# A change to a kernel

A Trainium2 kernel in Tile. Each change is traced through the code before it is run; then its result is given, and at the end why.

## The reference

~~~python
import math
import jax, jax.numpy as jnp
from jax import lax
import numpy as np
D_MODEL = 1024
BATCH = 1
SEQ = 512
DEPTH = 2
DEC_BATCH = 1
DEC_SEQ = 1024
PAST_LEN = 128
N_HEADS = 8
N_KV_HEADS = 2
HEAD_DIM = 64
ATT_WIDTH = N_HEADS * HEAD_DIM
KV_WIDTH = N_KV_HEADS * HEAD_DIM
WINDOW = 128
BLOCK = 128
ROPE_DIM = HEAD_DIM // 4
ROPE_THETA = 500000.0
F_GROUPS = 4
F_GROUP_DIM = 128
F_WIDTH = F_GROUPS * F_GROUP_DIM
PLE_DIM = 256
EPS = 1e-6
SPLITS = [ATT_WIDTH, KV_WIDTH, KV_WIDTH, ATT_WIDTH, F_WIDTH, F_WIDTH, D_MODEL, D_MODEL]
IN_WIDTH = sum(SPLITS)
SPLIT_IDX = list(np.cumsum(SPLITS)[:-1])
kernel_name = "hybrid_window_gqa_fnet_gated_encoder"
def rmsnorm(x, g):
    xf = x.astype(jnp.float32)
    y = xf * lax.rsqrt(jnp.mean(xf * xf, axis=-1, keepdims=True) + EPS)
    return (y * g.astype(jnp.float32)).astype(x.dtype)
def partial_rope(x, pos):
    half = ROPE_DIM // 2
    inv_freq = ROPE_THETA ** (-jnp.arange(0, ROPE_DIM, 2, dtype=jnp.float32) / ROPE_DIM)
    ang = pos.astype(jnp.float32)[:, None] * inv_freq[None, :]
    cos = jnp.cos(ang)[None, :, None, :].astype(x.dtype)
    sin = jnp.sin(ang)[None, :, None, :].astype(x.dtype)
    x1 = x[..., :half]
    x2 = x[..., half:ROPE_DIM]
    return jnp.concatenate([x1 * cos - x2 * sin, x2 * cos + x1 * sin, x[..., ROPE_DIM:]], axis=-1)
def band_attention(q, k, v, sink):
    B, S = q.shape[0], q.shape[1]
    nb = S // BLOCK
    R = N_HEADS // N_KV_HEADS
    qb = q.reshape(B, nb, BLOCK, N_KV_HEADS, R, HEAD_DIM)
    pad = ((0, 0), (BLOCK, BLOCK), (0, 0), (0, 0))
    kp = jnp.pad(k, pad).reshape(B, nb + 2, BLOCK, N_KV_HEADS, HEAD_DIM)
    vp = jnp.pad(v, pad).reshape(B, nb + 2, BLOCK, N_KV_HEADS, HEAD_DIM)
    kw = jnp.concatenate([kp[:, :-2], kp[:, 1:-1], kp[:, 2:]], axis=2)
    vw = jnp.concatenate([vp[:, :-2], vp[:, 1:-1], vp[:, 2:]], axis=2)
    s = jnp.einsum('bnqgrd,bnkgd->bngrqk', qb, kw).astype(jnp.float32) * (1.0 / math.sqrt(HEAD_DIM))
    qi = jnp.arange(BLOCK)[:, None]
    ki = jnp.arange(3 * BLOCK)[None, :]
    rel = ki - BLOCK - qi
    jpos = jnp.arange(nb)[:, None, None] * BLOCK + (ki - BLOCK)[None]
    valid = (jnp.abs(rel)[None] <= WINDOW) & (jpos >= 0) & (jpos < S)
    s = jnp.where(valid[None, :, None, None], s, -1e30)
    sk = sink.astype(jnp.float32).reshape(N_KV_HEADS, R)[None, None, :, :, None, None]
    m = jnp.maximum(jnp.max(s, axis=-1, keepdims=True), sk)
    e = jnp.exp(s - m)
    pr = (e / (jnp.sum(e, axis=-1, keepdims=True) + jnp.exp(sk - m))).astype(v.dtype)
    o = jnp.einsum('bngrqk,bnkgd->bnqgrd', pr, vw)
    return o.reshape(B, S, ATT_WIDTH)
def fourier_mix(u, w_fmix):
    B, S = u.shape[0], u.shape[1]
    ug = u.reshape(B, S, F_GROUPS, F_GROUP_DIM).astype(jnp.float32)
    f = jnp.real(jnp.fft.fft2(ug, axes=(1, 3), norm='ortho')).astype(u.dtype)
    y = jnp.einsum('bsgc,gcd->bsgd', f, w_fmix)
    return y.reshape(B, S, F_WIDTH)
def trunk(x, p, ln1, w_in, sink, w_fmix, w_ao, w_fo, w_out, w_pe, ln_pg, w_pg, ln_f):
    B, S, _ = x.shape
    pos = jnp.arange(S)
    h = x
    for i in range(DEPTH):
        hn = rmsnorm(h, ln1[i])
        z = hn @ w_in[i]
        q, k, v, ga, uf, gf, mga, mgf = jnp.split(z, SPLIT_IDX, axis=-1)
        q = partial_rope(q.reshape(B, S, N_HEADS, HEAD_DIM), pos)
        k = partial_rope(k.reshape(B, S, N_KV_HEADS, HEAD_DIM), pos)
        v = v.reshape(B, S, N_KV_HEADS, HEAD_DIM)
        a = band_attention(q, k, v, sink[i]) * jax.nn.silu(ga)
        f = fourier_mix(uf, w_fmix[i]) * jax.nn.silu(gf)
        merged = jax.nn.sigmoid(mga) * (a @ w_ao[i]) + jax.nn.sigmoid(mgf) * (f @ w_fo[i])
        h = h + merged @ w_out[i]
        gate = jax.nn.sigmoid(rmsnorm(h, ln_pg[i]) @ w_pg[i])
        h = h + (p[i].astype(h.dtype) @ w_pe[i]) * gate
    return rmsnorm(h, ln_f)
def setup_inputs(seed: int = 0) -> dict:
    key = jax.random.key(seed)
    ks = jax.random.split(key, 16)
    f32 = jnp.float32
    nrm = lambda k, shape, scale: jax.random.normal(k, shape, f32) * scale
    return {
        "x_prompt": nrm(ks[0], (BATCH, SEQ, D_MODEL), 1.0),
        "x_sample": nrm(ks[1], (DEC_BATCH, DEC_SEQ, D_MODEL), 1.0),
        "p_prompt": nrm(ks[2], (DEPTH, BATCH, SEQ, PLE_DIM), 1.0),
        "p_sample": nrm(ks[3], (DEPTH, DEC_BATCH, DEC_SEQ, PLE_DIM), 1.0),
        "ln1": 1.0 + nrm(ks[4], (DEPTH, D_MODEL), 0.01),
        "w_in": nrm(ks[5], (DEPTH, D_MODEL, IN_WIDTH), D_MODEL ** -0.5),
        "sink": nrm(ks[6], (DEPTH, N_HEADS), 0.5),
        "w_fmix": nrm(ks[7], (DEPTH, F_GROUPS, F_GROUP_DIM, F_GROUP_DIM), F_GROUP_DIM ** -0.5),
        "w_ao": nrm(ks[8], (DEPTH, ATT_WIDTH, D_MODEL), ATT_WIDTH ** -0.5),
        "w_fo": nrm(ks[9], (DEPTH, F_WIDTH, D_MODEL), F_WIDTH ** -0.5),
        "w_out": nrm(ks[10], (DEPTH, D_MODEL, D_MODEL), 0.5 * D_MODEL ** -0.5),
        "w_pe": nrm(ks[11], (DEPTH, PLE_DIM, D_MODEL), 0.5 * PLE_DIM ** -0.5),
        "ln_pg": 1.0 + nrm(ks[12], (DEPTH, D_MODEL), 0.01),
        "w_pg": nrm(ks[13], (DEPTH, D_MODEL, D_MODEL), D_MODEL ** -0.5),
        "ln_f": 1.0 + nrm(ks[14], (D_MODEL,), 0.01),
    }
def reference(x_prompt, x_sample, p_prompt, p_sample, ln1, w_in, sink, w_fmix, w_ao, w_fo,
              w_out, w_pe, ln_pg, w_pg, ln_f):
    y_prompt = trunk(x_prompt, p_prompt, ln1, w_in, sink, w_fmix, w_ao, w_fo, w_out, w_pe, ln_pg, w_pg, ln_f)
    y_sample = trunk(x_sample, p_sample, ln1, w_in, sink, w_fmix, w_ao, w_fo, w_out, w_pe, ln_pg, w_pg, ln_f)
    return (y_prompt, y_sample)
_drawn_inputs = setup_inputs
def setup_inputs(seed=0):
    import zlib
    import numpy as np
    out = dict(_drawn_inputs(seed))
    spreads = {}
    factors = {'ln1': 8.0, 'sink': 8.0, 'ln_pg': 8.0, 'ln_f': 5.745}
    for name, (base, spread) in spreads.items():
        noise = np.random.default_rng([zlib.crc32(name.encode()), seed]).standard_normal(out[name].shape)
        drawn = base * np.exp(spread * noise) if base else spread * noise
        out[name] = __import__('jax').numpy.asarray(drawn.astype(out[name].dtype))
    for name, factor in factors.items():
        out[name] = (out[name] * factor).astype(out[name].dtype)
    return out
~~~

## The kernel

This version passes the check below. Parts that the changes do not touch are left out, as marked.

~~~python
import math
from contextlib import ExitStack
import numpy as np
import concourse.bass as bass
import concourse.tile as tile
from concourse import mybir
from concourse._compat import with_exitstack
F32 = mybir.dt.float32
F32R = mybir.dt.float32r
I32 = mybir.dt.int32
AF = mybir.ActivationFunctionType
ALU = mybir.AluOpType
PSUM = bass.MemoryType.PSUM
DRAM = bass.MemoryType.DRAM
P = 128
D = 1024
KD = D // P
DEPTH = 2
T = 512
SEQS = ((0, 512, (0,)), (1, 1024, (1, 2)))
CHUNK_SEQ = (0, 1, 1)
CHUNK_POS = (0, 0, 512)
NCH = 3
EPS = 1e-6
# ... lines 25 to 33 stand in the diff
    nc = tc.nc
    V, S, G, PE, SY = nc.vector, nc.scalar, nc.gpsimd, nc.tensor, nc.sync
    cpool = ctx.enter_context(tc.tile_pool(name="const", bufs=1))
    sb = ctx.enter_context(tc.tile_pool(name="sb", bufs=1))
    ps = ctx.enter_context(tc.tile_pool(name="ps", bufs=1, space=PSUM))
    dr = ctx.enter_context(tc.tile_pool(name="dr", bufs=1, space=DRAM))
    count, turn = [0], [0]
# ... lines 41 to 43 left out
    def sbt(shape, dt, tag, bufs=None):
        return sb.tile(shape, dt, tag=tag, name=nm(tag), bufs=bufs or BUFS[tag])
    def scr():
        return sbt([P, T], F32, "scr")
    def big(shape, dt=F32):
# ... lines 49 to 57 stand in the diff
        return t.bitcast(F32)
    def hi_lo(hi, lo, src, lo_eng):
        S.copy(hi, src)
        lo_eng.tensor_tensor(lo, src, f(hi), op=ALU.subtract)
    def halves(src, lo_eng):
        t = big([P, 2, T], F32R)
        hi_lo(t[:, 0, :], t[:, 1, :], src, lo_eng)
        return t
    def mm3_steps(out, ws, xs, each):
        n = len(ws)
        for i, ((wh, wl), (xh, xl)) in enumerate(zip(ws, xs)):
            PE.matmul(out, wh, xh, start=i == 0, stop=False)
            PE.matmul(out, wh, xl, start=False, stop=False)
            PE.matmul(out, wl, xh, start=False, stop=i == n - 1)
            if (i + 1) % each == 0 and i + 1 < n:
                yield
    def mm3(out, ws, xs):
        for _ in mm3_steps(out, ws, xs, len(ws)):
            pass
# ... lines 77 to 87 left out
    dftc_sb = cpool.tile([P, 2, 2, P], F32R, tag="dftc_sb", name="dftc_sb")
    alt_sb = cpool.tile([P, 2], F32R, tag="alt_sb", name="alt_sb")
    def late_constants():
        SY.dma_start(mask_sb, mask)
        SY.dma_start(sink_sb, sink.partition_broadcast(P))
        V.tensor_scalar_mul(nsink_sb, sink_sb, -1.0)
        raw = big([P, 2, P])
        SY.dma_start(raw, dftc)
        hi_lo(dftc_sb[:, :, 0, :], dftc_sb[:, :, 1, :], raw, V)
        raw = big([P, 2])
        SY.dma_start(raw, alt)
        V.tensor_copy(alt_sb, raw)
    H = [dram([KD, P, T], f"h{c}") for c in range(NCH)]
    Q = [dram([P, 8, T], f"q{c}") for c in range(NCH)]
    K = [dram([P, 2, 2, s[1]], f"k{s[0]}") for s in SEQS]
    VV = [dram([s[1] // P, P, 2 * P], f"v{s[0]}") for s in SEQS]
    U = [dram([4, P, s[1]], f"u{s[0]}") for s in SEQS]
# ... lines 105 to 157 stand in the diff
                    if k == 1:
                        yield
            yield from product(0, a, "B11", True)
            s1 = scr()
            S.copy(s1, a)
# ... lines 163 to 178 left out
            yield from product(5, b, "T4", False)
            V.tensor_tensor(s1, b, s1, op=ALU.add)
            finish(1, 0, s1, True)
            yield
            yield from product(6, c, "B22", False)
# ... lines 184 to 190 stand in the diff
    def tick():
        due = [e for e in late if e[0] <= 1]
        late[:] = [e for e in late if e[0] > 1]
        for e in late:
            e[0] -= 1
        for _, fn in due:
            fn()
    def split(h, gain, k):
        t = big([P, 2, T], F32R)
        g = ln_sb[:, gain, k : k + 1]
        S.activation(t[:, 0, :], h, AF.Copy, scale=g)
        V.scalar_tensor_tensor(t[:, 1, :], h, g, f(t[:, 0, :]), op0=ALU.mult, op1=ALU.subtract)
        return t[:, 0, :], t[:, 1, :]
    class Norm:
        def __init__(self):
            self.acc = None
        def add(self, h, eng=G):
            if self.acc is None:
                self.acc = scr()
                S.activation(self.acc, h, AF.Square)
            else:
                sq = scr()
                S.activation(sq, h, AF.Square)
                eng.tensor_tensor(self.acc, self.acc, sq, op=ALU.add)
        def stats(self):
            st = pst("misc")
            for j in range(4):
                PE.matmul(st[:, j : j + 1], self.acc[:, j * P : (j + 1) * P], mean_sb, start=True, stop=True)
            v, r, z = (sbt([P, 4], F32, "tiny") for _ in range(3))
            V.tensor_scalar(v, st[:, 0:4], EPS, None, op0=ALU.add)
            V.tensor_scalar(r.bitcast(I32), v.bitcast(I32), 1, None, op0=ALU.arith_shift_right)
            V.tensor_scalar(r.bitcast(I32), r.bitcast(I32), -1.0, float(0x5F3759DF), op0=ALU.mult, op1=ALU.add)
            for _ in range(3):
                V.scalar_tensor_tensor(z, r, -0.5, r, op0=ALU.mult, op1=ALU.mult)
                V.tensor_tensor(z, z, v, op=ALU.mult)
                V.scalar_tensor_tensor(r, z, 1.5, r, op0=ALU.add, op1=ALU.mult)
            self.r = r
        def scale(self):
            rb_ps, r = pst("misc"), self.r
            for j in range(4):
                PE.transpose(rb_ps[:, j * P : (j + 1) * P], r[:, j : j + 1].to_broadcast([P, P]), ident_sb)
            rb = scr()
            V.tensor_copy(rb, rb_ps)
            return rb
    def normed(h, k, gain, rb):
        V.scalar_tensor_tensor(h, h, ln_sb[:, gain, k : k + 1], rb, op0=ALU.mult, op1=ALU.mult)
    def two(t):
        return t[:, 0, :], t[:, 1, :]
    def pair_parts(x, b11, b12, b21, b22):
        t1, t2 = scr(), scr()
        x["B11"].append(two(halves(b11, V)))
        G.tensor_tensor(t1, b12, b11, op=ALU.subtract)
        G.tensor_tensor(t2, b22, t1, op=ALU.subtract)
        x["T2"].append(two(halves(t2, V)))
        x["T1"].append(two(halves(t1, V)))
        G.tensor_tensor(b12, b22, b12, op=ALU.subtract)
        x["T3"].append(two(halves(b12, V)))
        x["B21"].append(two(halves(b21, V)))
# ... lines 249 to 256 stand in the diff
                    normed(hs[j][i], k + 4 * j, gain, rbs[i])
            yield
            pair_parts(x, hs[0][0], hs[0][1], hs[1][0], hs[1][1])
            yield
# ... lines 261 to 274 stand in the diff
            s, pos = CHUNK_SEQ[c], CHUNK_POS[c]
            tp = pst("misc")
            for j in range(4):
                PE.transpose(tp[:, j * P : (j + 1) * P], a[:, j * P : (j + 1) * P], ident_sb)
            t = big([P, 4, 4, 64], F32R)
# ... lines 280 to 284 left out
        def finish(self, m, c, out, in_sbuf):
            s, pos = CHUNK_SEQ[c], CHUNK_POS[c]
            def copied():
                if in_sbuf:
                    return out
                a = scr()
# ... lines 291 to 297 stand in the diff
            elif m == MT_V:
# ... lines 299 to 308 stand in the diff
                b = scr()
                S.activation(b, out, AF.Tanh, scale=0.5)
                V.scalar_tensor_tensor(b, b, 1.0, out, op0=ALU.add, op1=ALU.mult)
                SY.dma_start(GU[c][m - MT_GA if m < MT_U else 4 + m - MT_GF], b)
            else:
# ... lines 314 to 422 stand in the diff
                if m % 3 == 2:
                    S.activation(h, h, AF.Copy, scale=g)
                    G.tensor_tensor(o, h, r, op=ALU.mult)
# ... lines 426 to 473 stand in the diff
            SY.dma_start(raw, p[l, c].rearrange("k p t -> p k t"))
            return raw
        ws, raws = {}, []
        for k in range(2):
            raws.append(big([P, 2, T]))
            SY.dma_start(raws[-1], w_pe[l, k].rearrange("p (i d) -> p i d", i=2))
        raw = load(0)
# ... lines 481 to 486 left out
        for c in range(NCH):
            ts = [halves(raw[:, k, :], V) for k in range(2)]
            parts = [(t[:, 0, :], t[:, 1, :]) for t in ts]
            yield
            for m in range(KD):
                if m == 4 and c + 1 < NCH:
                    raw = load(c + 1)
                o = slice(m % 4 * P, m % 4 * P + P)
                out = pst("mm")
# ... lines 496 to 506 stand in the diff
        def load(u):
            c, b, kv = units[u]
            s, (qb, k0, k1) = CHUNK_SEQ[c], window(c, b)
            if kv == 0:
                blocks[c, b] = {}
# ... lines 512 to 520 left out
        def scores(u):
            c, b, kv = units[u]
# ... lines 523 to 528 left out
            for i in range(4):
                head = 4 * kv + i
                sc = pst("sc")
# ... lines 532 to 535 left out
                pr, e = t[:, i % 2, :], slice(i, i + 1)
# ... lines 537 to 541 left out
                S.activation(pr, pr, AF.Exp, bias=nmx[:, e], scale=0.125, accum_out=rs[:, e])
                if i % 2:
                    yield
            V.tensor_tensor(es, sink_sb[:, l, 4 * kv : 4 * kv + 4], nmx, op=ALU.add)
            S.activation(es, es, AF.Exp)
# ... lines 547 to 564 stand in the diff
                    tp = pst("misc")
                    for i in range(4):
                        PE.transpose(tp[:, i * P : (i + 1) * P], probs[i][:, kt * P : (kt + 1) * P], ident_sb)
                    ts.append(halves(tp, V))
                    yield
                if kt:
                    for j in range(2):
                        PE.matmul(o, vw[:, kt - 1, kv * P : (kv + 1) * P], ts[kt - 1][:, j, :],
# ... lines 573 to 587 stand in the diff
        yield
        if slim:
            for u in range(len(units)):
                yield from scores(u)
# ... lines 592 to 605 left out
    def fourier(l, s):
        n_tok, chunks = SEQS[s][1], SEQS[s][2]
        half, quart = n_tok // 2, n_tok // 4
        n = n_tok // 512
        norm, tabs = 1.0 / math.sqrt(n_tok * P), (tab0, tab1)
        def load(g):
            u = big([P, n_tok])
            SY.dma_start(u, U[s][g])
            return u
        def fold(u):
            uf = big([P, 2, half])
# ... lines 617 to 620 left out
            us = []
            for i in range(2):
                t = big([P, 2, half], F32R)
                hi_lo(t[:, 0, :], t[:, 1, :], uf[:, i, :], V)
                us.append((t[:, 0, :], t[:, 1, :]))
            um = sbt([P, 2, 2], F32R, "tiny")
# ... lines 627 to 655 stand in the diff
            us, um = folded
            if g < 3:
                u = load(g + 1)
            ab = []
# ... lines 660 to 666 stand in the diff
                        PE.matmul(pm[:, j : j + 2 * P], uh, cw[i][:, :, gs], start=True, stop=False)
                        PE.matmul(pm[:, j : j + P], ul, cw[i][:, 0, gs], start=False, stop=True)
                    pv = pm[:, : 2 * n * P].rearrange("p (t h d) -> p t h d", t=n, h=2)
                    av = a[:, par * n * P : (par + 1) * n * P].rearrange("p (t d) -> p t d", t=n)
                    S.copy(av, pv[:, :, 1])
                    V.tensor_tensor(av, av, pv[:, :, 0], op=ALU.add)
                yield
                t = big([P, 2, 2 * n * P], F32R)
# ... lines 675 to 681 stand in the diff
            V.tensor_scalar_mul(am[:, 1:2], pm[:, 0:1], -norm)
            yield
            gus = []
            for c in chunks:
                gus.append(scr())
                SY.dma_start(gus[-1], GU[c][4 + g])
# ... lines 688 to 694 stand in the diff
                mm3(acc[i][:, :quart], wx, [(tab[i][:, 0, t, :], tab[i][:, 1, t, :]) for t in range(n)])
                if i == 0:
                    for t in range(n):
                        for j in range(2):
                            PE.matmul(acc[0][:, quart : quart + 2], wx[t][j], alt_sb,
# ... lines 700 to 728 left out
    def chain(*gens):
        for g in gens:
            yield from g
    def run(main, others):
        n, due = 0, 0.0
        aux, start, rate = others.pop(0) if others else (iter(()), 0, 0.0)
        for _ in main:
            n += 1
            if others and n == others[0][1]:
                for _ in aux:
                    pass
                aux, start, rate = others.pop(0)
            if n >= start:
                due += rate
                while due >= 1.0:
                    due -= 1.0
# ... lines 745 to 808 stand in the diff
    mask[:, 2] = np.where(i[None, :] <= i[:, None], 0.0, -1e30)
    def cs(a, n, scale):
        a = a % n
        w = 2.0 * np.pi * a / n
        c = np.where((4 * a) % n == 0, np.round(np.cos(w)), np.cos(w))
# ... lines 814 to 816 left out
    def table(n_tok):
        n, quart = n_tok // 512, n_tok // 4
        out = np.zeros((P, 4, n, quart), np.float64)
        scale = 1.0 / math.sqrt(n_tok * P)
        for par in range(2):
# ... lines 822 to 827 left out
    return dict(
        rope=rope.astype(f32), ident=np.eye(P, dtype=f32), mask=mask.reshape(P, 3 * P), dftc=dftc,
        tab0=table(512), tab1=table(1024), alt=alt.astype(f32),
    )
def _columns():
    heads = [h for i in range(4) for h in (i, 4 + i)]
# ... lines 834 to 840 stand in the diff
def kernel(**inputs):
    import concourse.bacc as bacc
    from concourse.bass_utils import run_bass_kernel_spmd
    a = {k: np.asarray(v) for k, v in inputs.items()}
    cols, perm = _columns()
    def chunks(prompt, sample):
# ... lines 847 to 849 left out
    def tiles(w):
        d, k, m = w.shape
        return np.ascontiguousarray(w.reshape(d, k // P, P, m // P, P).transpose(0, 3, 2, 1, 4))
    arrays = dict(
        x=chunks(a["x_prompt"][0], a["x_sample"][0]),
        p=chunks(a["p_prompt"][:, 0], a["p_sample"][:, 0]),
        w_in=tiles(a["w_in"][:, :, cols]),
        w_af=tiles(np.concatenate([a["w_ao"][:, perm], a["w_fo"]], axis=1)),
        w_out=tiles(a["w_out"]), w_pe=a["w_pe"].reshape(DEPTH, 2, P, D), w_pg=tiles(a["w_pg"]),
        w_fm=np.ascontiguousarray(a["w_fmix"].transpose(0, 2, 1, 3)),
# ... lines 860 to 875 left out
~~~

## The check

Each version is built for the chip and then run in the instruction-level simulator with its race detector on. The run must end, and the outputs must be finite and agree with the reference within bounds. A version can fail by a data race, a semaphore race, a deadlock, NaN or inf, wrong values, a read of memory that it has not written, or a refusal by the build. The simulator fills memory that was never written with NaN and refuses most reads of bytes that still belong to an earlier tile. Tile gives a tile its slot at its first write; tiles of one tag take their slots in the order in which the code first writes them, while other ready work may be reordered; a deadlock over slots is found when the kernel is built.

## Change 1, to the kernel above

~~~diff
--- before.py
+++ after.py
@@ -25,9 +25,8 @@
 MT_K, MT_V, MT_Q, MT_GA, MT_U, MT_GF, MT_G = 0, 1, 2, 6, 10, 14, 18
 NMT = 34
 PAIR = (1, 2)
-ORDER = (1, 2, 0)
 BUFS = dict(act=45, scr=16, tiny=12, stat=20)
-PS_BUFS = dict(mm=3, sc=2, o=2, misc=1)
+PS_BUFS = dict(mm=3, sc=2, o=1, misc=2)
 @with_exitstack
 def trunk(ctx: ExitStack, tc: tile.TileContext, x, p, w_in, w_af, w_out, w_pe, w_pg, w_fm,
           ln, sink, rope, ident, mask, dftc, tab0, tab1, alt, y):
@@ -49,9 +48,11 @@
         return sbt(shape, dt, "act")
     def pst(tag):
         return ps.tile([P, T], F32, tag=tag, name=nm(tag), bufs=PS_BUFS[tag])
+    def any_ps():
+        turn[0] += 1
+        return pst(("mm", "sc", "mm", "sc", "mm", "o")[turn[0] % 6])
     def mm_ps():
-        turn[0] += 1
-        return pst(("mm", "sc", "o", "mm", "sc", "o", "mm")[turn[0] % 7])
+        return pst("mm")
     def dram(shape, name):
         return dr.tile(shape, F32, tag=name, name=name)
     def f(t):
@@ -105,53 +106,68 @@
     GU = [dram([8, P, T], f"gu{c}") for c in range(NCH)]
     GT = [dram([2 * KD, P, T], f"gt{c}") for c in range(NCH)]
     FX = [dram([P, 8, T], f"fx{c}") for c in range(NCH)]
-    PL = [dram([KD, P, T], f"pl{c}") for c in range(NCH)]
-    def load_w(src, pieces=((4, G), (4, G))):
-        raw = big([P, KD, P])
-        out, at = [None] * KD, 0
-        t = [big([P, 2, 4, P], F32R) for _ in range(2)]
-        for n, eng in pieces:
-            r, q = slice(at, at + n), slice(at % 4, at % 4 + n)
-            SY.dma_start(raw[:, r], src[:, r])
-            hi_lo(t[at // 4][:, 0, q], t[at // 4][:, 1, q], raw[:, r], eng)
-            at += n
-        return [(t[k // 4][:, 0, k % 4, :], t[k // 4][:, 1, k % 4, :]) for k in range(KD)]
+    CW = dram([P, 2, 2, 4 * P], "cw")
+    TAB = [dram([P, 4, 2, s[1] // 512, s[1] // 4], f"tab{s[0]}") for s in SEQS]
+    PL = [[dram([KD, P, T], f"pl{l}{c}") for c in range(NCH)] for l in range(DEPTH)]
+    class Weights:
+        def __init__(self, sources, engs):
+            self.sources, self.engs, self.raw, self.w, self.at = sources, engs, {}, {}, 0
+        def load(self, i):
+            if i < len(self.sources):
+                self.raw[i] = big([P, KD, P])
+                for r in (slice(0, 4), slice(4, 8)):
+                    SY.dma_start(self.raw[i][:, r], self.sources[i][:, r])
+        def split(self, i):
+            if i < len(self.sources):
+                self.w[i] = []
+                for r, eng in zip((slice(0, 4), slice(4, 8)), self.engs):
+                    t = big([P, 2, 4, P], F32R)
+                    hi_lo(t[:, 0], t[:, 1], self.raw[i][:, r], eng)
+                    self.w[i] += [(t[:, 0, k, :], t[:, 1, k, :]) for k in range(4)]
+        def start(self):
+            self.load(0)
+            self.load(1)
+            self.split(0)
+        def get(self):
+            i = self.at
+            self.at += 1
+            self.load(i + 2)
+            self.split(i + 1)
+            return self.w.pop(i)
     class Pair:
         ORDER = ("A11", "S2", "S1", "S3", "A12", "A22", "S4")
-        LEAD = 2
-        def __init__(self, src0, src1):
-            r0, r1 = big([P, KD, P]), big([P, KD, P])
-            SY.dma_start(r0, src0)
-            SY.dma_start(r1, src1)
-            self.a = dict(A11=r0[:, :4], A12=r0[:, 4:], A21=r1[:, :4], A22=r1[:, 4:])
-            self.w = {}
-        def prepare(self, i):
-            a, name = self.a, self.ORDER[i]
-            if name == "S2":
-                a["S1"], a["S2"] = sbt([P, 4, P], F32, "scr"), sbt([P, 4, P], F32, "scr")
-                G.tensor_tensor(a["S1"], a["A21"], a["A22"], op=ALU.add)
-                G.tensor_tensor(a["S2"], a["S1"], a["A11"], op=ALU.subtract)
-            elif name == "S3":
-                a["S3"] = sbt([P, 4, P], F32, "scr")
-                G.tensor_tensor(a["S3"], a["A11"], a["A21"], op=ALU.subtract)
-            elif name == "S4":
-                a["S4"] = a["S2"]
-                G.tensor_tensor(a["S4"], a["A12"], a["S2"], op=ALU.subtract)
-            t = big([P, 2, 4, P], F32R)
-            hi_lo(t[:, 0], t[:, 1], a[name], V if i % 2 else G)
-            self.w[name] = [(t[:, 0, k, :], t[:, 1, k, :]) for k in range(4)]
-        def steps(self, x, finish, following):
+        def __init__(self, sources):
+            self.sources, self.a, self.w = sources, {}, {}
+        def load(self, p):
+            if 2 * p < len(self.sources):
+                r0, r1 = big([P, KD, P]), big([P, KD, P])
+                SY.dma_start(r0, self.sources[2 * p])
+                SY.dma_start(r1, self.sources[2 * p + 1])
+                self.a[p] = dict(A11=r0[:, :4], A12=r0[:, 4:], A21=r1[:, :4], A22=r1[:, 4:])
+        def prepare(self, n):
+            for b in range(len(self.w), min(n + 1, 7 * (len(self.sources) // 2))):
+                p, i = divmod(b, 7)
+                a, name = self.a[p], self.ORDER[i]
+                if name == "S2":
+                    a["S1"], a["S2"] = sbt([P, 4, P], F32, "scr"), sbt([P, 4, P], F32, "scr")
+                    G.tensor_tensor(a["S1"], a["A21"], a["A22"], op=ALU.add)
+                    G.tensor_tensor(a["S2"], a["S1"], a["A11"], op=ALU.subtract)
+                elif name == "S3":
+                    a["S3"] = sbt([P, 4, P], F32, "scr")
+                    G.tensor_tensor(a["S3"], a["A11"], a["A21"], op=ALU.subtract)
+                elif name == "S4":
+                    a["S4"] = a["S2"]
+                    G.tensor_tensor(a["S4"], a["A12"], a["S2"], op=ALU.subtract)
+                t = big([P, 2, 4, P], F32R)
+                hi_lo(t[:, 0], t[:, 1], a[name], V if i % 2 else G)
+                self.w[b] = [(t[:, 0, k, :], t[:, 1, k, :]) for k in range(4)]
+        def steps(self, p, x, finish, lead):
             a, b, c = pst("mm"), pst("mm"), pst("mm")
-            nxt = None
             def product(i, bank, xs, first):
-                nonlocal nxt
-                if i == 3 and following is not None:
-                    nxt = following()
-                if i + self.LEAD < 7:
-                    self.prepare(i + self.LEAD)
-                elif nxt is not None:
-                    nxt.prepare(i + self.LEAD - 7)
-                for k, ((wh, wl), (xh, xl)) in enumerate(zip(self.w[self.ORDER[i]], x[xs])):
+                if i == 2:
+                    self.load(p + 1)
+                self.prepare(7 * p + i + lead)
+                for k, ((wh, wl), (xh, xl)) in enumerate(zip(self.w[7 * p + i], x[xs])):
                     for n, (w, v) in enumerate(((wh, xh), (wh, xl), (wl, xh))):
                         PE.matmul(bank, w, v, start=first and k == 0 and n == 0, stop=k == 3 and n == 2,
                                   skip_group_check=True)
@@ -184,7 +200,6 @@
             V.tensor_tensor(q, c, q, op=ALU.add)
             finish(0, 1, q, True)
             yield
-            return nxt
     late = []
     def after(n, fn):
         late.append([n, fn])
@@ -249,8 +264,8 @@
         G.tensor_tensor(b21, b21, t2, op=ALU.subtract)
         x["T4"].append(two(halves(b21, V)))
         x["B22"].append(two(halves(b22, V)))
-    def pair_normed(x, gain, rbs, tile):
-        for k in range(4):
+    def pair_normed(x, gain, rbs, tile, rows):
+        for k in rows:
             hs = [[tile(i, kk) for i in range(2)] for kk in (k, k + 4)]
             for j in range(2):
                 for i in range(2):
@@ -261,14 +276,16 @@
     class Projection:
         def __init__(self, l, chunks):
             self.rope = {}
-            for c in chunks:
-                self.rope[c] = big([P, 2, T])
-                SY.dma_start(self.rope[c], rope[:, :, CHUNK_POS[c] : CHUNK_POS[c] + T].rearrange("i p t -> p i t"))
-        def roped(self, out, c):
+            for i in range(2):
+                for c in chunks:
+                    self.rope[c, i] = big([P, 2, T])
+                    at = slice(CHUNK_POS[c], CHUNK_POS[c] + T)
+                    SY.dma_start(self.rope[c, i], rope[i, :, :, at].rearrange("i p t -> p i t"))
+        def roped(self, out, c, i):
             a, b = scr(), scr()
-            V.tensor_tensor(a, out, self.rope[c][:, 0, :], op=ALU.mult)
-            V.stream_shuffle(b, out, [i + 8 if i < 8 else i - 8 if i < 16 else i for i in range(32)])
-            G.tensor_tensor(b, b, self.rope[c][:, 1, :], op=ALU.mult)
+            V.tensor_tensor(a, out, self.rope[c, i][:, 0, :], op=ALU.mult)
+            V.stream_shuffle(b, out, [j ^ 8 if i else j ^ 1 for j in range(32)])
+            G.tensor_tensor(b, b, self.rope[c, i][:, 1, :], op=ALU.mult)
             V.tensor_tensor(a, a, b, op=ALU.add)
             return halves(a, V)
         def transposed(self, a, c):
@@ -291,7 +308,7 @@
                 S.copy(a, out)
                 return a
             if m == MT_K:
-                t = self.roped(out, c)
+                t = self.roped(out, c, 0)
                 for r in (0, 64):
                     for kv in range(2):
                         SY.dma_start(K[s][r : r + 64, kv, :, pos : pos + T], f(t)[64 * kv : 64 * kv + 64])
@@ -299,10 +316,10 @@
                 a = copied()
                 after(1, lambda: self.transposed(a, c))
             elif m < MT_GA:
-                t = self.roped(out, c)
-                to = Q[c].rearrange("(a d) h t -> d a h t", a=2)
-                for kv in range(2):
-                    SY.dma_start(to[:, :, 4 * kv + m - MT_Q, :], f(t)[64 * kv : 64 * kv + 64])
+                t = self.roped(out, c, 1) if m == MT_Q else halves(out, V)
+                for i in range(2):
+                    r = 64 * i + 16 * (m - MT_Q)
+                    SY.dma_start(Q[c][r : r + 16].rearrange("d h t -> (d h) t"), f(t)[:, i, :])
             elif MT_U <= m < MT_GF:
                 SY.dma_start(U[s][m - MT_U, :, pos : pos + T], copied())
             elif m < MT_G:
@@ -314,109 +331,105 @@
                 a = out if in_sbuf else scr()
                 S.activation(a, out, AF.Tanh, scale=0.5)
                 SY.dma_start(GT[c][m - MT_G], a)
-    def project_prompt(l, source, rb):
-        us = []
+    def first_prompt(parts):
+        us, n = [], Norm()
         for k in range(0, KD, 2):
             us.append(big([P, 2, T]))
-            for i in range(2):
-                SY.dma_start(us[-1][:, i, :], source[k + i])
-        if rb is None:
-            n = Norm()
-            for k in range(KD):
-                n.add(us[k // 2][:, k % 2, :], V)
-            n.stats()
-            yield
-            rb = n.scale()
-        parts = []
+            SY.dma_start(us[-1], x[0, k : k + 2].rearrange("k p t -> p k t"))
+        yield
         for k in range(KD):
-            h = us[k // 2][:, k % 2, :]
+            n.add(us[k // 2][:, k % 2, :], V)
+            yield
+        n.stats()
+        yield
+        yield from prompt_normed(parts, 0, n, us)
+    def prompt_normed(parts, l, n, hs):
+        rb = n.scale()
+        yield
+        for k in range(KD):
+            h = hs[k // 2][:, k % 2, :]
             normed(h, k, l, rb)
             parts.append(two(halves(h, V)))
-        w = load_w(w_in[l, 0])
+            yield
+    def project_prompt(l, parts, ws):
         p = Projection(l, (0,))
-        yield "made"
         for m in range(NMT):
-            following = load_w(w_in[l, m + 1]) if m + 1 < NMT else load_w(w_af[l, 0])
-            out = pst("mm")
+            w, out = ws.get(), mm_ps()
             yield from mm3_steps(out, w, parts, 2)
             tick()
             p.finish(m, 0, out, False)
             yield
-            w = following
-        handed.append(w)
-    def project_pair(l, x, w):
+    def project_pair(l, x, ws):
         p = Projection(l, PAIR)
         for m in range(0, NMT, 2):
-            steps = w.steps(x, lambda i, j, out, sb: p.finish(m + i, PAIR[j], out, sb),
-                            (lambda: Pair(w_in[l, m + 2], w_in[l, m + 3])) if m + 2 < NMT else None)
-            while True:
-                try:
-                    next(steps)
-                except StopIteration as e:
-                    w = e.value
-                    break
+            for _ in ws.steps(m // 2, x, lambda i, j, out, sb: p.finish(m + i, PAIR[j], out, sb),
+                              4 if m < MT_GA else 2):
                 tick()
                 yield
-    def merge(l, w):
+    def mixed(c, tiles, parts):
+        for k in tiles:
+            t = scr()
+            SY.dma_start(t, FX[c][:, k, :])
+            yield
+            parts[c].append(two(halves(t, V)))
+    def merge(l, chunks, parts, ws, bank, groups):
         last = l == DEPTH - 1
-        raws, first = early.pop(), early.pop()
-        parts = {1: first}
-        merged = [[] for _ in range(NCH)]
+        merged = {c: [] for c in chunks}
+        outs = {c: [] for c in chunks}
         for m in range(KD):
-            following = load_w(w_af[l, m + 1] if m + 1 < KD else w_out[l, 0])
-            for c in ORDER:
+            w = ws.get()
+            for c in chunks:
                 ga, gf = scr(), scr()
-                if m == 0 and c != 0:
-                    parts[ORDER[c]] = split_mixed(raws)
-                    if c == 1:
-                        raws = load_mixed(0)
                 SY.dma_start(ga, GT[c][2 * m])
                 SY.dma_start(gf, GT[c][2 * m + 1])
-                ao, fo = mm_ps(), mm_ps()
+                ao, fo = bank(), bank()
                 mm3(ao, w[:4], parts[c][:4])
+                yield
                 mm3(fo, w[4:], parts[c][4:])
                 V.scalar_tensor_tensor(ga, ga, 1.0, ao, op0=ALU.add, op1=ALU.mult)
                 V.scalar_tensor_tensor(gf, gf, 1.0, fo, op0=ALU.add, op1=ALU.mult)
-                if m % 2 == 0:
-                    merged[c].append(big([P, 2, T]))
-                G.tensor_tensor(merged[c][-1][:, m % 2, :], ga, gf, op=ALU.add)
-            w = following
-        parts = {}
-        for c in ORDER:
-            ts = [halves(merged[c][k // 2][:, k % 2, :], V) for k in range(KD)]
-            parts[c] = [(t[:, 0, :], t[:, 1, :]) for t in ts]
-        hs, norm, rb = [[] for _ in range(NCH)], [Norm() for _ in range(NCH)], [None] * NCH
+                if len(chunks) == 1:
+                    G.tensor_tensor(gf, ga, gf, op=ALU.add)
+                    outs[c].append(two(halves(gf, V)))
+                else:
+                    if m % 2 == 0:
+                        merged[c].append(big([P, 2, T]))
+                    G.tensor_tensor(merged[c][-1][:, m % 2, :], ga, gf, op=ALU.add)
+                yield
+        if len(chunks) > 1:
+            for c in chunks:
+                outs[c] = [two(halves(merged[c][k // 2][:, k % 2, :], V)) for k in range(KD)]
+        hs, norm, rb = {c: [] for c in chunks}, {c: Norm() for c in chunks}, {}
         for m in range(KD):
-            following = load_w(w_out[l, m + 1] if m + 1 < KD else w_pg[l, 0])
-            for c in ORDER:
-                out = mm_ps()
-                mm3(out, w, parts[c])
+            w = ws.get()
+            for c in chunks:
+                out = bank()
                 old = scr()
                 SY.dma_start(old, x[c, m] if l == 0 else H[c][m])
+                yield from mm3_steps(out, w, outs[c], 4)
                 if m % 2 == 0:
                     hs[c].append(big([P, 2, T]))
                 h = hs[c][-1][:, m % 2, :]
                 V.scalar_tensor_tensor(h, out, 0.25, old, op0=ALU.mult, op1=ALU.add)
                 norm[c].add(h)
-            w = following
-        parts = [None] * NCH
-        for c in ORDER:
-            parts[c] = [split(hs[c][k // 2][:, k % 2, :], 2 + l, k) for k in range(KD)]
-        norm2, norm = norm, [Norm() for _ in range(NCH)]
+                yield
+        parts = {c: [split(hs[c][k // 2][:, k % 2, :], 2 + l, k) for k in range(KD)] for c in chunks}
+        norm2, norm = norm, {c: Norm() for c in chunks}
         def finish(m, c, out):
             if m == 0:
                 rb[c] = norm2[c].scale()
             pl, a = scr(), scr()
-            SY.dma_start(pl, PL[c][m])
+            SY.dma_start(pl, PL[l][c][m])
             V.tensor_tensor(a, out, rb[c], op=ALU.mult)
             S.activation(a, a, AF.Tanh, scale=0.5)
             V.scalar_tensor_tensor(a, a, 1.0, pl, op0=ALU.add, op1=ALU.mult)
             h = hs[c][m // 2][:, m % 2, :]
             V.scalar_tensor_tensor(h, a, 0.5, h, op0=ALU.mult, op1=ALU.add)
-            norm[c].add(h, V if (m > 3 if last and c == 0 else m == KD - 1) else G)
+            norm[c].add(h, V if m > 3 else G)
             if not last:
                 SY.dma_start(H[c][m], h)
         def result(c):
+            norm[c].stats()
             r = norm[c].scale()
             for m in range(KD):
                 o, h, g = scr(), hs[c][m // 2][:, m % 2, :], ln_sb[:, 4, m : m + 1]
@@ -426,48 +439,23 @@
                 else:
                     V.scalar_tensor_tensor(o, h, g, r, op0=ALU.mult, op1=ALU.mult)
                 SY.dma_start(y[c, m], o)
-        groups = ((1, 2), (0,)) if last else (ORDER,)
-        for n, group in enumerate(groups):
+        for group in groups:
             for m in range(KD):
-                if m + 1 < KD or n + 1 < len(groups):
-                    alone = last and (m == KD - 1 or n == 1)
-                    following = load_w(w_pg[l, (m + 1) % KD], ((4, G), (4, V)) if alone else ((4, G), (4, G)))
-                else:
-                    following = None
+                w = ws.get()
                 for c in group:
-                    out = mm_ps()
-                    mm3(out, w, parts[c])
+                    out = bank()
+                    yield from mm3_steps(out, w, parts[c], 4)
                     tick()
                     if m == 0:
                         norm2[c].stats()
                         after(min(2, len(group)), lambda c=c, out=out: finish(0, c, out))
                     else:
                         finish(m, c, out)
-                w = following
-            if not last:
-                pass
-            elif n == 0:
+                    yield
+            if last:
                 for c in group:
-                    norm[c].stats()
                     result(c)
-            else:
-                norm[0].stats()
-                result(0)
-        return hs, norm
-    def load_mixed(c):
-        ts = [big([P, 2, T]) for _ in range(4)]
-        for k, t in enumerate(ts):
-            SY.dma_start(t, FX[c][:, 2 * k : 2 * k + 2, :])
-        return ts
-    def split_mixed(raws):
-        ts = [halves(raws[k // 2][:, k % 2, :], V) for k in range(8)]
-        return [(t[:, 0, :], t[:, 1, :]) for t in ts]
-    def start_merge():
-        raws = load_mixed(1)
-        for _ in range(4):
-            yield
-        early.append(split_mixed(raws))
-        early.append(load_mixed(2))
+        done.append((hs, norm))
     def embed(l):
         def load(c):
             raw = big([P, 2, T])
@@ -496,11 +484,12 @@
                 mm3(out, [(ws[k, m // 4][:, 0, o], ws[k, m // 4][:, 1, o]) for k in range(2)], parts)
                 a = scr()
                 S.copy(a, out)
-                SY.dma_start(PL[c][m], a)
+                SY.dma_start(PL[l][c][m], a)
                 yield
     def attention(l, chunks, slim):
         units = [(c, b, kv) for c in chunks for b in range(4) for kv in range(2)]
         blocks = {}
+        lo, up = slice(0, 64), slice(64, 128)
         def window(c, b):
             qb, n_blocks = CHUNK_POS[c] // P + b, SEQS[CHUNK_SEQ[c]][1] // P
             return qb, max(qb - 1, 0), min(qb + 2, n_blocks)
@@ -547,18 +536,19 @@
             V.tensor_tensor(rd, rs, es, op=ALU.add)
             V.reciprocal(rd, rd)
             for i, pr in enumerate(probs):
-                V.tensor_scalar_mul(pr, pr, rd[:, i : i + 1])
+                S.activation(pr, pr, AF.Copy, scale=rd[:, i : i + 1])
             blocks[c, b][kv]["probs"] = probs
         def values(u):
             c, b, kv = units[u]
             _, k0, k1 = window(c, b)
             nk, vw, probs = k1 - k0, blocks[c, b]["vw"], blocks[c, b][kv]["probs"]
             o = pst("o")
-            blocks[c, b][kv]["o"] = o
-            if kv == 1:
-                gate = scr()
+            if kv == 0:
+                gate, a2 = scr(), scr()
                 SY.dma_start(gate.rearrange("p (i t) -> p i t", i=4),
                              GU[c][0:4, :, b * P : (b + 1) * P].rearrange("i p t -> p i t"))
+                blocks[c, b].update(gate=gate, a2=a2)
+            gate, a2 = blocks[c, b]["gate"], blocks[c, b]["a2"]
             ts = []
             for kt in range(nk + 1):
                 if kt < nk:
@@ -573,15 +563,11 @@
                                   start=kt == 1 and j == 0, stop=kt == nk and j == 1)
                     yield
             yield
+            a, (main, rest) = scr(), ((lo, up), (up, lo))[kv]
+            S.copy(a[main, :], o[rest, :])
+            V.tensor_tensor(a2[main, :], o[main, :], a[main, :], op=ALU.add)
             if kv == 1:
                 yield
-                o = [blocks[c, b][i]["o"] for i in range(2)]
-                a, a2 = scr(), scr()
-                lo, up = slice(0, 64), slice(64, 128)
-                S.copy(a[lo, :], o[0][up, :])
-                S.copy(a[up, :], o[1][lo, :])
-                V.tensor_tensor(a2[lo, :], o[0][lo, :], a[lo, :], op=ALU.add)
-                V.tensor_tensor(a2[up, :], o[1][up, :], a[up, :], op=ALU.add)
                 G.tensor_tensor(a2, a2, gate, op=ALU.mult)
                 SY.dma_start(FX[c][:, 0:4, b * P : (b + 1) * P], a2.rearrange("p (i t) -> p i t", i=4))
         load(0)
@@ -627,29 +613,41 @@
             S.copy(um[:, 0, :], u[:, half : half + 2])
             V.tensor_tensor(um[:, 1, :], u[:, half : half + 2], f(um[:, 0, :]), op=ALU.subtract)
             return us, um
-        wraw = big([P, 4 * P])
-        SY.dma_start(wraw.rearrange("p (g d) -> p g d", g=4), w_fm[l])
+        cw = [big([P, 2, 4 * P], F32R) for _ in range(2)]
+        if s == 0:
+            wraw = big([P, 4 * P])
+            SY.dma_start(wraw.rearrange("p (g d) -> p g d", g=4), w_fm[l])
+        else:
+            for i in range(2):
+                SY.dma_start(f(cw[i]), CW[:, i])
         u = load(0)
-        raws = [big([P, 2, n, quart]) for _ in range(2)]
-        for i, raw in enumerate(raws):
-            SY.dma_start(raw, tabs[s][:, 2 * i : 2 * i + 2])
-        yield
-        yield
-        wt = halves(wraw, V)
+        if s == 0:
+            t = big([P, 4, 2, n, quart], F32R)
+            tab = [t[:, i] for i in range(4)]
+        else:
+            tab = [big([P, 2, n, quart], F32R) for _ in range(4)]
+        if l == 0:
+            raws = [big([P, 2, n, quart]) for _ in range(2)]
+            for i, raw in enumerate(raws):
+                SY.dma_start(raw, tabs[s][:, 2 * i : 2 * i + 2])
+        else:
+            for i in range(4):
+                SY.dma_start(f(tab[i]), TAB[s][:, i])
+        yield
+        yield
         folded = fold(u)
-        yield
-        cw = []
-        for i in range(2):
-            pm = pst("misc")
-            mm3(pm, [(dftc_sb[:, i, 0, :], dftc_sb[:, i, 1, :])], [(wt[:, 0, :], wt[:, 1, :])])
-            cw.append(halves(pm, V))
-            yield
-        tab = []
-        for raw in raws:
+        if s == 0:
+            wt = halves(wraw, V)
             for i in range(2):
-                t = big([P, 2, n, quart], F32R)
-                hi_lo(t[:, 0], t[:, 1], raw[:, i], G)
-                tab.append(t)
+                pm = pst("misc")
+                mm3(pm, [(dftc_sb[:, i, 0, :], dftc_sb[:, i, 1, :])], [(wt[:, 0, :], wt[:, 1, :])])
+                hi_lo(cw[i][:, 0, :], cw[i][:, 1, :], pm, V)
+                SY.dma_start(CW[:, i], f(cw[i]))
+                yield
+        if l == 0:
+            for i in range(4):
+                hi_lo(tab[i][:, 0], tab[i][:, 1], raws[i // 2][:, i % 2], G)
+                SY.dma_start(TAB[s][:, i], f(tab[i]))
         yield
         for g in range(4):
             gs = slice(g * P, (g + 1) * P)
@@ -660,7 +658,7 @@
             for i in range(2):
                 a = scr()[:, : 2 * n * P]
                 for par in range(2):
-                    pm = pst("misc")
+                    pm = pst(("misc", "o", "misc")[(2 * i + par) % 3])
                     for t in range(n):
                         j, lo = 2 * t * P, 2 * t * P + par
                         uh, ul = (z[:, lo : lo + 2 * P - 1 : 2] for z in us[i])
@@ -675,7 +673,7 @@
                 hi_lo(t[:, 0, :], t[:, 1, :], a, V)
                 ab.append(t)
                 yield
-            pm = pst("misc")
+            pm = pst("o")
             mm3(pm[:, 0:2], [(cw[0][:, 0, gs], cw[0][:, 1, gs])], [(um[:, 0, :], um[:, 1, :])])
             am = sbt([P, 2], F32, "tiny")
             V.tensor_scalar_mul(am[:, 0:1], pm[:, 0:1], norm)
@@ -688,7 +686,7 @@
             if g < 3:
                 folded = fold(u)
             yield
-            acc = [pst("sc"), pst("sc"), pst("o"), pst("o")]
+            acc = [pst("sc"), pst("sc"), pst("misc"), pst("misc")]
             for i in range(4):
                 a, par = ab[i // 2], i % 2
                 wx = [(a[:, 0, (par * n + t) * P :][:, :P], a[:, 1, (par * n + t) * P :][:, :P]) for t in range(n)]
@@ -745,64 +743,91 @@
                     next(aux, None)
         for _ in aux:
             pass
-    early, handed = [], []
-    def first_pair(into):
+    done = []
+    def first_pair(xs):
         us, ns = {}, [Norm(), Norm()]
+        for k in range(0, KD, 2):
+            for i, c in enumerate(PAIR):
+                u = big([P, 2, T])
+                SY.dma_start(u, x[c, k : k + 2].rearrange("k p t -> p k t"))
+                us[i, k], us[i, k + 1] = u[:, 0, :], u[:, 1, :]
+        yield
         for k in range(KD):
-            u = big([P, 2, T])
-            for i, c in enumerate(PAIR):
-                SY.dma_start(u[:, i, :], x[c, k])
-                us[i, k] = u[:, i, :]
             for i in range(2):
-                ns[i].add(us[i, k], V if k % 2 else G)
-            if k % 2:
-                yield
+                ns[i].add(us[i, k], V if (k + i) % 2 else G)
+            yield
+        yield from pair_scaled(xs, 0, ns, lambda i, k: us[i, k])
+    def pair_scaled(xs, l, ns, tile):
         for n in ns:
             n.stats()
         yield
-        rbs = [n.scale() for n in ns]
-        yield
-        late_constants()
-        yield from pair_normed(into, 0, rbs, lambda i, k: us[i, k])
-    def next_pair(into, l, hs, norm):
-        ns = [norm[c] for c in PAIR]
-        for n in ns:
-            n.stats()
-        yield
-        rbs = [n.scale() for n in ns]
-        yield
-        yield from pair_normed(into, l, rbs, lambda i, k: hs[PAIR[i]][k // 2][:, k % 2, :])
+        rbs.extend(n.scale() for n in ns)
+        yield
+        tiles.append(tile)
+    def pair_made(xs, l):
+        yield from pair_normed(xs, l, rbs, tiles[-1], range(3))
+    def streams(l):
+        last = l == DEPTH - 1
+        tail = [w_af[l, m] for m in range(KD)] + [w_out[l, m] for m in range(KD)]
+        gate = [w_pg[l, m] for m in range(KD)]
+        return tail + gate + tail + (gate + gate if last else gate)
+    def w_ins(l):
+        return [w_in[l, m] for m in range(NMT)]
     SY.dma_start(ident_sb, ident)
-    hs, norm, rb = None, None, None
+    parts, tiles, rbs = [], [], []
+    first = first_prompt(parts)
+    run(embed(0), [(first, 1, 0.7)])
+    late_constants()
+    ws = Weights(w_ins(0), (G, V))
+    ws.start()
     for l in range(DEPTH):
-        xs = empty = {n: [] for n in ("B11", "T2", "T1", "T3", "B21", "T4", "B22")}
-        w = None
-        run(embed(l), [(first_pair(xs) if l == 0 else next_pair(xs, l, hs, norm), 2 if l == 0 else 1, 1.0 if l else 0.7)])
-        if l:
+        last = l == DEPTH - 1
+        xs = {n: [] for n in ("B11", "T2", "T1", "T3", "B21", "T4", "B22")}
+        rbs.clear()
+        if l == 0:
+            make = first_pair(xs)
+        else:
+            make = pair_scaled(xs, l, [norm[c] for c in PAIR], lambda i, k: hs[PAIR[i]][k // 2][:, k % 2, :])
+        run(project_prompt(l, parts, ws), [
+            (make, 2, 0.35),
+            (chain(attention(l, (0,), False), fourier(l, 0), pair_made(xs, l)), 4 * MT_U, 1.8),
+        ])
+        for _ in pair_normed(xs, l, rbs, tiles[-1], range(3, 4)):
+            pass
+        pairs = Pair(w_ins(l))
+        pairs.load(0)
+        pairs.prepare(3)
+        ws = Weights(streams(l) + ([] if last else w_ins(l + 1)), (G, G))
+        fx = {c: [] for c in range(NCH)}
+        run(project_pair(l, xs, pairs), [
+            (attention(l, PAIR, True), 14 * 5, 1.4),
+        ])
+        ws.start()
+        for _ in mixed(0, range(8), fx):
+            pass
+        run(merge(l, (0,), fx, ws, mm_ps, ((0,),)), [
+            (chain(fourier(l, 1), mixed(1, range(8), fx), mixed(2, range(8), fx)), 1, 1.4),
+        ])
+        hs, norm = done.pop()
+        parts = []
+        aux = []
+        if not last:
             norm[0].stats()
-            rb = norm[0].scale()
-        w = Pair(w_in[l, 0], w_in[l, 1])
-        for i in range(Pair.LEAD):
-            w.prepare(i)
-        run(project_pair(l, xs, w), [(attention(l, PAIR, True), 14 * 5, 1.33)])
-        prompt = project_prompt(l, x[0] if l == 0 else H[0], rb)
-        while next(prompt) != "made":
-            pass
-        run(prompt, [
-            (fourier(l, 1), 2, 1.7),
-            (chain(attention(l, (0,), False), start_merge(), fourier(l, 0)), 4 * MT_U, 1.8),
-        ])
-        hs, norm = merge(l, handed.pop())
+            aux = [(prompt_normed(parts, l + 1, norm[0], hs[0]), 2 * 2 * KD, 0.4)]
+            run(embed(l + 1), [])
+        run(merge(l, PAIR, fx, ws, any_ps, ((1,), (2,)) if last else (PAIR,)), aux)
+        hs, norm = done.pop()
 def _constants():
     f32 = np.float32
     inv = (f32(500000.0) ** (-np.arange(0, 16, 2, dtype=f32) / f32(16))).astype(f32)
     ang = np.arange(1024, dtype=f32)[:, None] * inv[None, :]
     cos, sin = np.cos(ang.astype(np.float64)).T, np.sin(ang.astype(np.float64)).T
-    rope = np.zeros((2, P, 1024), np.float64)
-    rope[0] = 1.0
-    for r in (0, 64):
-        rope[0, r : r + 8], rope[0, r + 8 : r + 16] = cos, cos
-        rope[1, r : r + 8], rope[1, r + 8 : r + 16] = -sin, sin
+    rope = np.zeros((2, 2, P, 1024), np.float64)
+    rope[:, 0] = 1.0
+    for r in range(16):
+        sign = 1.0 if r % 2 else -1.0
+        for rows, j in (((r, 64 + r), 0), (slice(8 * r, 8 * r + 8), 1)):
+            rope[j, 0, rows], rope[j, 1, rows] = cos[r // 2], sign * sin[r // 2]
     i = np.arange(P)
     mask = np.zeros((P, 3, P), f32)
     mask[:, 0] = np.where(i[None, :] >= i[:, None], 0.0, -1e30)
@@ -834,7 +859,10 @@
     perm = np.concatenate([np.arange(h * 64, h * 64 + 64) for h in heads])
     q, k, v, ga, uf, gf, mga, mgf = (int(z) for z in np.cumsum([0, 512, 128, 128, 512, 512, 512, 1024]))
     r = np.arange
-    cols = [k + r(128), v + r(128), q + perm, ga + perm, uf + r(512), gf + r(512)]
+    order = np.concatenate([np.arange(16).reshape(2, 8).T.ravel(), np.arange(16, 64)])
+    k_cols = np.concatenate([k + order, k + 64 + order])
+    q_cols = q + (order[:, None] + 64 * r(8)[None, :]).ravel()
+    cols = [k_cols, v + r(128), q_cols, ga + perm, uf + r(512), gf + r(512)]
     for m in range(8):
         cols += [mga + m * 128 + r(128), mgf + m * 128 + r(128)]
     return np.concatenate(cols), perm
~~~

### Trace

1. The diff, in order.
- Header: `ORDER` goes; `PS_BUFS` becomes mm=3, sc=2, o=1, misc=2, which is eight banks.
- `any_ps` cycles mm/sc/o; `mm_ps` is mm only.
- DRAM: `CW` and `TAB` are new; `PL` is now per layer.
- `Weights` is a prefetching stream; `Pair` becomes one object over all sources, with `lead`.
- `pair_normed` takes `rows`; `Projection` loads two rope tiles per chunk.
- K and Q get a new row order, shuffles, Q stores, `_constants` and `_columns`.
- `merge` becomes a generator over `chunks`; `mixed` replaces the early loads.
- `values`: `o` is consumed per kv, and gate loads at kv 0.
- `fourier`: cw and tables cached in DRAM, some PSUM on "o", `acc` on sc, sc, misc, misc.
- The driver is reordered.

2. K rows. `order` is 0,8,1,9,..., so row 2i holds dim i and row 2i+1 holds dim i+8. `j ^ 1` swaps them. `sign` is -1 for even r, giving x1·cos − x2·sin on even rows and x2·cos + x1·sin on odd rows. Rows r and 64+r serve the two kv heads. Other rows have cosine one and sine zero. The K arithmetic holds.

3. Q rows. `q_cols` puts column 8·d'+h. Tile MT_Q holds d' 0..15, exactly the rope dims, and `j ^ 8` turns d' into d'^1 inside each 32 rows. The table rows `8*r:8*r+8` agree. For m=5, d' is 48..63 with no rope. The store hits `Q[c][r:r+16]` with r = 64·i+16·(m−2): hi in rows 0..63, lo in 64..127, both [128,512]. Scores use head = 4·kv+i, and the head index is natural here. K has the same d order, so the dot product is unchanged.

4. Pair stream. `self.w` is never popped, so `len(self.w)` is the next block. Start: `prepare(3)` makes 0..3. p=0, i=0, lead 4 makes 4; i=2 runs `self.load(p + 1)` before `prepare(6)`; i=3 makes block 7 from `a[1]`, already loaded. When lead drops to 2, at m=6, the range is empty until consumption catches up. At p=16 the `min` caps at 119. Every `self.w[7 * p + i]` exists.

5. Weights stream. `start` loads 0 and 1 and splits 0; `get` i loads i+2 and splits i+1, so raw i+1 was loaded one get earlier. Counts for layer 0: 24 gets by `merge((0,))`, 24 by `merge(PAIR)`, then 34 w_in. Last layer: 24, then 16+8+8. `streams` gives tail+gate+tail+gate, doubled at the end when last. They match.

6. Are the names written before use? `late_constants()` runs before any fourier or attention. `done`, `rbs`, `tiles` are set in `trunk` before the generators run. The layer-1 lambda reads `hs` late, but `hs` is rebound only after `merge((0,))`, past its last use in `pair_normed(..., range(3, 4))`. `rb[c]` is set by `finish(0, ...)`: with a group of two, chunk 1's entry goes 2, then 1, then is due at m=1's tick, ahead of `finish(1, 1)`. A group of one is due at the next tick. Order holds.

7. Are the prompt's fourier reads traced after their writes? U ends at m=13 and GF at m=17, about 72 main yields at four per m. The aux starts at 40 with rate 1.8. Attention has at least 16 printed score yields and 52 value yields (nk = 2,3,3,2), 68 in all, so fourier begins near n=77. U and GU are already written. `mixed(1)` and `mixed(2)` follow `fourier(l, 1)` in one chain, so FX is complete for them. `mixed(0)` follows the prompt run.

8. DRAM caches. `CW` is written by s=0 and read by s=1 in the same layer; `TAB` is written at l=0 and read at l=1 by the same s. Shapes: TAB[1][:, i] is [128,2,2,256] and `tab[i]` the same. For s=0, `t` is [128,4,2,1,128], 4 KiB, the act size of the other tiles.

9. act has 45 slots. Prompt end: parts 8, stream about 7, xs 21, us 4: 40. Pair start at i=2: xs 28, rope 4, four prepared blocks, raws 4, then block 6: 41, with K/Q halves transient, drained by their own stores. Merge of the pair, phase two: outs 16, hs 8, stream 7, next prompt parts 8: 39. Then the split's 16 replace outs, whose readers do not depend on them. No act cycle appears.

10. PSUM one bank at a time. `values` writes `o`, then `S.copy(a[main, :], o[rest, :])` and the add read it in the same unit; nothing holds it to the next. Both halves of a2 are written by kv 0 and kv 1 before the gate multiply. The add has one PSUM input, which the Trainium skill's PSUM page permits. In `fourier` the indices 0..3 give misc, o, misc, misc, and each `pm` is read in its own trip.

11. Can `acc` on both misc banks close a cycle? In `merge((0,))`, `norm2[c].stats()` and `scale` take misc while `fourier(l, 1)` runs. `rb = scr()` is filled from `rb_ps`; if both acc banks were held and their readout needed a scr written after rb, misc would wait on scr and scr on misc. Timing: stats comes after main yield 33, aux near 46; scale after yield 35, aux near 49. Fourier shows 3 yields plus at least 6 per group, at least 27 in all; any yields inside the acc part stand in lines 700-728, left out. With 10 or 11 per group the total is 43 or 47 and acc is drained by the scale; about 12 would put the scale near group 3's acc. The printed lines neither show a yield between acc's writes and reads nor exclude one. The last layer's `result(0)` falls near aux step 67, beyond these totals too.

12. Other main users of misc. `transposed` runs at m=1, before fourier's start at 40. `make` needs 11 steps at 0.35 from n=2 and is drained at the switch. In `merge(PAIR)` the aux is `prompt_normed` alone, whose misc tile is copied at once. None of these meets acc.

13. In-place normalisation of `hs[0]` by `prompt_normed` comes after `SY.dma_start(H[c][m], h)`, so layer 1's residual reads `H` with the unnormalised value. `Norm.r` for the prompt stays in tiny across the merge, one of 12. `S.activation(pr, pr, AF.Copy, scale=...)` uses a per-partition pointer, which the Trainium skill's ScalarE page allows.

14. Weighing: values, indices and first-write order close. The riskiest new access is `acc` taking both misc banks beside `norm2[c].stats()` in `merge((0,))`; the printed yields place the two apart for moderate yield counts, but no printed line fully closes it. For the rest, the FX and Q/K relayout are closed by `chain(fourier(l, 1), mixed(1, ...), ...)` and by `order` shared between `k_cols` and `q_cols`. The forecast is a pass, with a build-time slot deadlock the main alternative.

Verdict before the run: it passes the check (chance of passing: 66 in 100).

### Result

The version passed the check. It also gave the right result on a Trainium2 chip.

## Why change 1 passed

A near version produced NaN or inf:

~~~text
NonfiniteError: gu0_88 has 49152 nan elements, 75%
~~~

From that version to this one:

~~~diff
--- before.py
+++ after.py
@@ -109,5 +109,5 @@
     CW = dram([P, 2, 2, 4 * P], "cw")
     TAB = [dram([P, 4, 2, s[1] // 512, s[1] // 4], f"tab{s[0]}") for s in SEQS]
-    PL = [dram([KD, P, T], f"pl{c}") for c in range(NCH)]
+    PL = [[dram([KD, P, T], f"pl{l}{c}") for c in range(NCH)] for l in range(DEPTH)]
     class Weights:
         def __init__(self, sources, engs):
@@ -420,5 +420,5 @@
                 rb[c] = norm2[c].scale()
             pl, a = scr(), scr()
-            SY.dma_start(pl, PL[c][m])
+            SY.dma_start(pl, PL[l][c][m])
             V.tensor_tensor(a, out, rb[c], op=ALU.mult)
             S.activation(a, a, AF.Tanh, scale=0.5)
@@ -485,5 +485,5 @@
                 a = scr()
                 S.copy(a, out)
-                SY.dma_start(PL[c][m], a)
+                SY.dma_start(PL[l][c][m], a)
                 yield
     def attention(l, chunks, slim):
@@ -791,5 +791,5 @@
         run(project_prompt(l, parts, ws), [
             (make, 2, 0.35),
-            (chain(attention(l, (0,), False), fourier(l, 0), pair_made(xs, l)), 4 * MT_U - 12, 1.7),
+            (chain(attention(l, (0,), False), fourier(l, 0), pair_made(xs, l)), 4 * MT_U, 1.8),
         ])
         for _ in pair_normed(xs, l, rbs, tiles[-1], range(3, 4)):
~~~

The place where it could most easily have broken is the attention gate load. `values` now issues it at `kv == 0`, a unit earlier than before, reading `GU[c][0:4, ...]`. Those four tiles are written in `finish` for m = 6 to 9. `project_prompt` yields four times per m (three from `mm3_steps(out, w, parts, 2)` over 8 operand pairs, one after `finish`), so tile m is stored by main yield 4(m+1): 28 for m = 6, 40 for m = 9. The start `4 * MT_U` is 40, so `run` first advances attention when all four stores are already in the code.

The near version started at `4 * MT_U - 12`, which is 28. Its message fits: one gate block is 4·128·128 = 65536 elements, and 49152 of them, 75%, are three unwritten tiles of four; only m = 6 had been stored. The reading instruction is not named, but of the printed reads of `GU` only the gate load spans four tiles; the block is likely that of the first unit, reached between yields 28 and 31. The rule comes from the code and the message: a DRAM read traced before its writer has nothing to wait for. The kernel before the change also started prompt attention at `4 * MT_U`, and read the gate only at `kv == 1`.

The trace in hindsight. The forecast was right. Step 12 has two slips that leave its conclusion standing: `finish` queues `transposed` at m = 1 after that trip's `tick()`, so it runs in the `tick()` of m = 2, and 40 is where attention starts, with `fourier` behind it near 77 as step 7 has it. No step closed the deciding risk, though: step 7 counted four yields per m and the start at 40, but set them only against `fourier`'s reads of U and of the upper half of GU. Step 10 mentions the gate multiply without asking who writes the gate's four tiles, which are complete exactly at yield 40. Step 14 ranks `acc` as the riskiest access, a doubt resting on left-out lines 700-728. The pass settles that the build found no slot deadlock among `acc`, `scale` and `scr`, and that the act slots, which step 9 summed only in part, suffice.

To carry over. When a generator is interleaved with the one that produces its DRAM inputs, or a load in it moves earlier, count the producer's yields up to the last store of every tile that load reads, and compare with the start count.
